# Two-layer trunk: SwiGLU blocks, chunked spatial gating, stick-breaking attention

A Trainium2 kernel in Tile, and a series of changes to it. Each change is traced through the code, then its result is given.

The kernel keeps the residual stream transposed in `xT` and streams every projection weight block through `Weights`: `nc.sync` loads a block into a `raw` tile (seven slots), and ScalarE and VectorE split it into a float32r high part and a low part (nine slots each). `mm3` adds three matmuls per product into PSUM banks of the `pg` and `py` pools, four banks each. `Rms` computes the norm factor next to the first matmuls, and the factor is applied to their results as `rb`, `rT` or `zscale`. Attention multiplies sigmoid weights by suffix products made with a scan. Tile orders readers behind writers and hands out slots, and `keep_in_program_order` additionally pins chosen instructions.

## The reference

~~~python
import math
import jax, jax.numpy as jnp
from jax import lax
import numpy as np
D_MODEL = 1024
BATCH = 1
SEQ = 256
DEPTH = 2
N_A = DEPTH // 2
N_B = DEPTH - N_A
D_FF = ((8 * D_MODEL // 3 + 127) // 128) * 128
FFN_RES_SCALE = 0.5
D_A = 2 * D_MODEL
CHUNK = 128
SGU_GROUPS = 8
SGU_GROUP_DIM = D_A // SGU_GROUPS
SB_HEADS = 16
SB_HEAD_DIM = D_MODEL // SB_HEADS
SB_KV_HEADS = 4
SB_GROUP = SB_HEADS // SB_KV_HEADS
Q_BLOCK = 128
NORM_EPS = 1e-6
LN_EPS = 1e-5
kernel_name = "yoco_gmlp_stickbreak_macaron"
def rms_norm(x, g):
    xf = x.astype(jnp.float32)
    y = xf * lax.rsqrt(jnp.mean(xf * xf, axis=-1, keepdims=True) + NORM_EPS)
    return (y * g.astype(jnp.float32)).astype(x.dtype)
def layer_norm(x, g, b):
    xf = x.astype(jnp.float32)
    mu = jnp.mean(xf, axis=-1, keepdims=True)
    xc = xf - mu
    var = jnp.mean(xc * xc, axis=-1, keepdims=True)
    y = xc * lax.rsqrt(var + LN_EPS) * g.astype(jnp.float32) + b.astype(jnp.float32)
    return y.astype(x.dtype)
def swiglu(h, w_in, w_out):
    gu = h @ w_in
    gate, up = jnp.split(gu, 2, axis=-1)
    return (jax.nn.silu(gate) * up) @ w_out
def chunked_sgu(h, w_in, ln_g, ln_b, w_s, b_s, w_out):
    B, S, _ = h.shape
    z = jax.nn.gelu(h @ w_in)
    u, v = jnp.split(z, 2, axis=-1)
    v = layer_norm(v, ln_g, ln_b)
    v = v.reshape(B, S // CHUNK, CHUNK, SGU_GROUPS, SGU_GROUP_DIM)
    causal = jnp.tril(jnp.ones((CHUNK, CHUNK), dtype=w_s.dtype))
    ws = w_s * causal[None]
    v = jnp.einsum('gts,bnsgc->bntgc', ws, v) + b_s.T[None, None, :, :, None]
    v = v.reshape(B, S, D_A)
    return (u * v) @ w_out
def stick_breaking_attention(q, k, v):
    B, S = q.shape[0], q.shape[1]
    nb = S // Q_BLOCK
    scale = 1.0 / math.sqrt(SB_HEAD_DIM)
    qf = (q.astype(jnp.float32) * scale).reshape(B, nb, Q_BLOCK, SB_KV_HEADS, SB_GROUP, SB_HEAD_DIM)
    qf = jnp.moveaxis(qf, 1, 0)
    kf = k.astype(jnp.float32)
    vf = v.astype(jnp.float32)
    key_pos = jnp.arange(S)
    def one_block(args):
        qb, bi = args
        q_pos = bi * Q_BLOCK + jnp.arange(Q_BLOCK)
        mask = key_pos[None, :] < q_pos[:, None]
        z = jnp.einsum('bqkgd,bskd->bkgqs', qb, kf)
        log_1m_beta = jnp.where(mask, jax.nn.log_sigmoid(-z), 0.0)
        rev = lax.cumsum(log_1m_beta, axis=4, reverse=True)
        excl = jnp.concatenate([rev[..., 1:], jnp.zeros_like(rev[..., :1])], axis=-1)
        a = jnp.where(mask, jnp.exp(jax.nn.log_sigmoid(z) + excl), 0.0)
        o = jnp.einsum('bkgqs,bskd->bqkgd', a, vf)
        return o.reshape(B, Q_BLOCK, SB_HEADS * SB_HEAD_DIM)
    o = lax.map(one_block, (qf, jnp.arange(nb)))
    o = jnp.moveaxis(o, 0, 1).reshape(B, S, SB_HEADS * SB_HEAD_DIM)
    return o.astype(q.dtype)
def setup_inputs(seed: int = 0) -> dict:
    key = jax.random.key(seed)
    ks = jax.random.split(key, 20)
    f32 = jnp.float32
    nrm = lambda k, shape, fan_in: jax.random.normal(k, shape, f32) * (fan_in ** -0.5)
    gain = lambda k, shape: 1.0 + 0.02 * jax.random.normal(k, shape, f32)
    HD = SB_HEADS * SB_HEAD_DIM
    KVD = SB_KV_HEADS * SB_HEAD_DIM
    return {
        "x": jax.random.normal(ks[0], (BATCH, SEQ, D_MODEL), f32),
        "ffn_norm": gain(ks[1], (DEPTH, 2, D_MODEL)),
        "ffn_w_in": nrm(ks[2], (DEPTH, 2, D_MODEL, 2 * D_FF), D_MODEL),
        "ffn_w_out": nrm(ks[3], (DEPTH, 2, D_FF, D_MODEL), D_FF),
        "mix_norm": gain(ks[4], (DEPTH, D_MODEL)),
        "a_w_in": nrm(ks[5], (N_A, D_MODEL, 2 * D_A), D_MODEL),
        "a_ln_g": gain(ks[6], (N_A, D_A)),
        "a_ln_b": 0.02 * jax.random.normal(ks[7], (N_A, D_A), f32),
        "a_w_s": 0.5 * nrm(ks[8], (N_A, SGU_GROUPS, CHUNK, CHUNK), CHUNK),
        "a_b_s": gain(ks[9], (N_A, SGU_GROUPS, CHUNK)),
        "a_w_out": nrm(ks[10], (N_A, D_A, D_MODEL), D_A),
        "kv_norm": gain(ks[11], (D_MODEL,)),
        "w_kv": nrm(ks[12], (D_MODEL, 2 * KVD), D_MODEL),
        "b_w_q": nrm(ks[13], (N_B, D_MODEL, HD), D_MODEL),
        "b_w_o": nrm(ks[14], (N_B, HD, D_MODEL), HD),
        "final_norm": gain(ks[15], (D_MODEL,)),
    }
def reference(x, ffn_norm, ffn_w_in, ffn_w_out, mix_norm, a_w_in, a_ln_g, a_ln_b, a_w_s,
              a_b_s, a_w_out, kv_norm, w_kv, b_w_q, b_w_o, final_norm):
    B, S, _ = x.shape
    k_shared = None
    v_shared = None
    for i in range(DEPTH):
        if i == N_A:
            kv = rms_norm(x, kv_norm) @ w_kv
            k_flat, v_flat = jnp.split(kv, 2, axis=-1)
            k_shared = k_flat.reshape(B, S, SB_KV_HEADS, SB_HEAD_DIM)
            v_shared = v_flat.reshape(B, S, SB_KV_HEADS, SB_HEAD_DIM)
        x = x + FFN_RES_SCALE * swiglu(rms_norm(x, ffn_norm[i, 0]), ffn_w_in[i, 0], ffn_w_out[i, 0])
        h = rms_norm(x, mix_norm[i])
        if i < N_A:
            x = x + chunked_sgu(h, a_w_in[i], a_ln_g[i], a_ln_b[i], a_w_s[i], a_b_s[i], a_w_out[i])
        else:
            j = i - N_A
            q = (h @ b_w_q[j]).reshape(B, S, SB_HEADS, SB_HEAD_DIM)
            x = x + stick_breaking_attention(q, k_shared, v_shared) @ b_w_o[j]
        x = x + FFN_RES_SCALE * swiglu(rms_norm(x, ffn_norm[i, 1]), ffn_w_in[i, 1], ffn_w_out[i, 1])
    return rms_norm(x, final_norm)
_drawn_inputs = setup_inputs
def setup_inputs(seed=0):
    import zlib
    import numpy as np
    out = dict(_drawn_inputs(seed))
    spreads = {}
    factors = {'ffn_norm': 3.791,
     'mix_norm': 4.031,
     'a_ln_g': 33.464,
     'a_ln_b': 32.377,
     'a_b_s': 5.034,
     'kv_norm': 21.57,
     'final_norm': 8.105}
    for name, (base, spread) in spreads.items():
        noise = np.random.default_rng([zlib.crc32(name.encode()), seed]).standard_normal(out[name].shape)
        drawn = base * np.exp(spread * noise) if base else spread * noise
        out[name] = __import__('jax').numpy.asarray(drawn.astype(out[name].dtype))
    for name, factor in factors.items():
        out[name] = (out[name] * factor).astype(out[name].dtype)
    return out
~~~

## The kernel

This version passes the check below.

~~~python
from contextlib import ExitStack
import concourse.bass as bass
import concourse.tile as tile
from concourse import mybir
from concourse.masks import make_identity
from concourse._compat import with_exitstack
F32 = mybir.dt.float32
F32R = mybir.dt.float32r
I32 = mybir.dt.int32
AF = mybir.ActivationFunctionType
ALU = mybir.AluOpType
PSUM = bass.MemoryType.PSUM
P = 128
T = 256
D = 1024
KC = D // P
DFF = 2816
NPAIR = DFF // 256
DA = 2048
UNIT = 1024
RMS_EPS = 1e-6
LN_EPS = 1e-5
RAW_AHEAD = 7
SPLIT_AHEAD = 5
WARM = 6, 10
ATT_STEPS = (
    "z0 p0 q2 z1 t0 z2 p1 v0 p2 t1 z3 v1 t2 q3 p3 z4 p4 y o0 z5 v2 "
    "t3 o1 p5 z6 v3 p6 t4 o2 z7 v4 t5 o3 p7 v5 t6 o4 v6 t7 o5 v7 o6 o7"
)
class Weights:
    def __init__(self, tc, raw_pool, hi_pool, lo_pool):
        self.nc = tc.nc
        self.keep_order = tc.keep_in_program_order
        self.strict = False
        self.behind = 0
        self.piece = UNIT
        self.pools = raw_pool, hi_pool, lo_pool
        self.sources = []
        self.places = []
        self.raw = {}
        self.parts = {}
        self.loaded = 0
        self.split = 0
    def add(self, source, place=0):
        self.sources.append(source)
        self.places.append(place)
        return len(self.sources) - 1
    def order(self, ins):
        return self.keep_order(ins) if self.strict else ins
    def run_to(self, load, split):
        nc = self.nc
        while self.loaded < min(load, len(self.sources)):
            i = self.loaded
            raw = self.pools[0].tile([P, UNIT], F32, tag="raw", name=f"raw{i}")
            src = self.sources[i]
            view = raw if len(src.shape) == 2 else raw.rearrange("p (k c) -> p k c", k=src.shape[1])
            nc.sync.dma_start(view, src)
            self.raw[i] = raw
            self.loaded += 1
        while self.split < min(split, len(self.sources)):
            i = self.split
            raw = self.raw.pop(i)
            hi, lo = (
                pool.tile([P, UNIT + 32], F32R, tag=f"w{p}", name=f"w{p}{i}")[:, self.places[i] : self.places[i] + UNIT]
                for pool, p in zip(self.pools[1:], ("hi", "lo"))
            )
            for c in range(0, UNIT, self.piece):
                cc = slice(c, c + self.piece)
                ins = nc.scalar.copy(hi[:, cc], raw[:, cc])
                self.order(ins)
                ins = nc.vector.tensor_sub(lo[:, cc], raw[:, cc], hi[:, cc].bitcast(F32))
                self.order(ins)
                if self.behind:
                    self.keep_order(ins)
                    self.behind -= 1
            self.parts[i] = hi, lo
            self.split += 1
    def get(self, i, inner):
        self.run_to(i + 1 + RAW_AHEAD, i + 1 + min(SPLIT_AHEAD, 2 + i // 2))
        hi, lo = self.parts.pop(i)
        if inner == UNIT:
            return hi, lo
        return tuple(t.rearrange("p (k c) -> p k c", c=inner) for t in (hi, lo))
@with_exitstack
def trunk(
    ctx: ExitStack,
    tc: tile.TileContext,
    x,
    ffn_norm,
    ffn_w_in,
    ffn_w_out,
    mix_norm,
    a_w_in,
    a_ln_g,
    a_ln_b,
    a_w_s,
    a_b_s,
    a_w_out,
    kv_norm,
    w_kv,
    b_w_q,
    b_w_o,
    final_norm,
    out,
):
    nc = tc.nc
    x = x[0]
    out = out[0]
    def gap(name, size):
        pool = ctx.enter_context(tc.tile_pool(name=name, bufs=1))
        pool.tile([P, size // 4], F32, name=f"{name}t")
    const = ctx.enter_context(tc.tile_pool(name="const", bufs=1))
    act = ctx.enter_context(tc.tile_pool(name="act", bufs=1))
    gap("gapw", 32)
    rawp = ctx.enter_context(tc.tile_pool(name="rawp", bufs=7))
    hip = ctx.enter_context(tc.tile_pool(name="hip", bufs=9))
    lop = ctx.enter_context(tc.tile_pool(name="lop", bufs=9))
    gap("gaph", 128)
    hp = ctx.enter_context(tc.tile_pool(name="hp", bufs=4))
    scr = ctx.enter_context(tc.tile_pool(name="scr", bufs=8))
    small = ctx.enter_context(tc.tile_pool(name="small", bufs=3))
    pg = ctx.enter_context(tc.tile_pool(name="pg", bufs=4, space=PSUM))
    py = ctx.enter_context(tc.tile_pool(name="py", bufs=4, space=PSUM))
    def gbank(name):
        return pg.tile([P, 512], F32, tag="pg", name=name)
    def ybank(name):
        return py.tile([P, 512], F32, tag="py", name=name)
    def scratch(name, width=512):
        return scr.tile([P, width], F32, tag="scr", name=name, padded_shape=[P, 516])
    def mm3(o, a, b, first, last):
        (ah, al), (bh, bl) = a, b
        nc.tensor.matmul(o, al, bh, start=first, stop=False, skip_group_check=True)
        nc.tensor.matmul(o, ah, bl, start=False, stop=False, skip_group_check=True)
        nc.tensor.matmul(o, ah, bh, start=False, stop=last, skip_group_check=True)
    def split(o_hi, o_lo, src):
        nc.scalar.copy(o_hi, src)
        nc.vector.tensor_sub(o_lo, src, o_hi.bitcast(F32))
    U_STEPS = [("in", 0), ("in", 1)]
    for j in range(2, 8):
        U_STEPS += [("in", j), ("mix", j - 2)]
        if j >= 3:
            U_STEPS += [("out", j - 3)]
    U_STEPS += [("mix", 6), ("out", 5), ("mix", 7), ("out", 6), ("out", 7)]
    W = Weights(tc, rawp, hip, lop)
    def cols(w, c0, kh):
        return w[kh * 512 : (kh + 1) * 512, c0 : c0 + 256].rearrange("(k p) c -> p k c", p=P)
    def rows(w, r0):
        return w[r0 : r0 + P, :]
    def plan_in_out(n, ins, w_out):
        steps = {}
        for j in range(n + 1):
            if j < n:
                steps["in", j] = [[W.add(cols(w, c0 + 256 * j, kh)) for w, c0 in ins] for kh in range(2)]
            if j:
                steps["out", j - 1] = [W.add(rows(w_out, 256 * (j - 1) + P * m), 16) for m in range(2)]
        return steps
    def plan_ffn(i, s):
        return plan_in_out(NPAIR, [(ffn_w_in[i, s], 0), (ffn_w_in[i, s], DFF)], ffn_w_out[i, s])
    plan00 = plan_ffn(0, 0)
    plan_v = [[W.add(cols(a_w_in[0], DA + 256 * j, kh)) for kh in range(2)] for j in range(8)]
    plan_u = {}
    for step in U_STEPS:
        kind, j = step
        if kind == "in":
            plan_u[step] = [W.add(cols(a_w_in[0], 256 * j, kh)) for kh in range(2)]
        elif kind == "out":
            plan_u[step] = [W.add(rows(a_w_out[0], 256 * j + P * m), 16) for m in range(2)]
    plan01 = plan_ffn(0, 1)
    plan_kv = [[W.add(cols(w_kv, 256 * j, kh)) for kh in range(2)] for j in range(2)]
    plan10 = plan_ffn(1, 0)
    plan_q = [[W.add(cols(b_w_q[0], 256 * j, kh)) for kh in range(2)] for j in range(4)]
    plan_o = [W.add(rows(b_w_o[0], P * b), 16) for b in range(8)]
    plan11 = plan_ffn(1, 1)
    xin = {}
    for hf in range(2):
        for tt in range(2):
            xin[tt, hf] = scratch(f"xin{tt}{hf}")
            nc.sync.dma_start(xin[tt, hf], x[tt * P : (tt + 1) * P, hf * 512 : (hf + 1) * 512])
        W.run_to(2 + 2 * hf, 0)
    ROWS = [[("ffn", ffn_norm.rearrange("a b (c p) -> (a b c) p", p=P))]]
    ROWS.append(
        [
            ("mix", mix_norm.rearrange("a (c p) -> (a c) p", p=P)),
            ("kv", kv_norm.rearrange("(c p) -> c p", p=P)),
            ("lng", a_ln_g.rearrange("a (c p) -> (a c) p", p=P)),
            ("lnb", a_ln_b.rearrange("a (c p) -> (a c) p", p=P)),
        ]
    )
    gT = [const.tile([P, sum(a.shape[0] for _, a in r)], F32, name=f"gT{i}") for i, r in enumerate(ROWS)]
    rowsb = [const.tile([t.shape[1], P], F32, name=f"rows{i}") for i, t in enumerate(gT)]
    gain_at = {}
    for i, group in enumerate(ROWS):
        r0 = 0
        for name, ap in group:
            n = ap.shape[0]
            gain_at[name] = gT[i], r0
            r0 += n
    def load_gains(i):
        for name, ap in ROWS[i]:
            r0 = gain_at[name][1]
            nc.scalar.dma_start(rowsb[i][r0 : r0 + ap.shape[0], :], ap)
    load_gains(0)
    ident = const.tile([P, P], F32, name="ident")
    make_identity(nc, ident)
    ones = const.tile([P, P], F32, name="ones")
    nc.vector.memset(ones, 1.0)
    table = const.tile([P, 1], F32, name="table")
    nc.scalar.activation(table, ones[:, :1], AF.Silu)
    def warm_up(n):
        bank = gbank("warm")
        for _ in range(n):
            W.order(nc.tensor.matmul(bank[:, :P], ones, ones, start=True, stop=True))
    def transpose_gains(i):
        n = gT[i].shape[1]
        pgain = gbank(f"pgain{i}")
        nc.tensor.transpose(pgain[:, :n], rowsb[i], ident[:n, :n])
        nc.vector.tensor_copy(gT[i], pgain[:, :n])
    def gain(name, i):
        t, c = gain_at[name]
        return t[:, c + i : c + i + 1]
    xT = act.tile([P, KC, T], F32, name="xT")
    xnh = act.tile([P, KC, T], F32R, name="xnh")
    xnl = act.tile([P, KC, T], F32R, name="xnl")
    acc = act.tile([P, T], F32, name="acc")
    rT = act.tile([P, 2], F32, name="rT")
    spare = act.tile([P, P + 1 + 2 * (T + 1)], F32, name="spare", padded_shape=[P, 672])
    rb = spare[:, :T]
    diag = spare[:, T : 2 * T].rearrange("p (n t) -> p n t", n=2)
    def prepare(d, gains, sq=True):
        for (name, i), h, l in gains:
            g = gain(name, i * KC + d)
            W.order(nc.scalar.activation(h[:, d, :], xT[:, d, :], AF.Copy, scale=g))
            W.order(
                nc.vector.scalar_tensor_tensor(
                    l[:, d, :], xT[:, d, :], g, h[:, d, :].bitcast(F32), ALU.mult, ALU.subtract
                )
            )
        if sq:
            square(d)
    def square(d):
        if d == 0:
            nc.scalar.activation(acc, xT[:, d, :], AF.Square)
        else:
            s = scratch(f"sq{d}", T)
            nc.scalar.activation(s, xT[:, d, :], AF.Square)
            nc.gpsimd.tensor_add(acc, acc, s)
    eps = const.tile([P, 1], F32, name="eps", padded_shape=[P, 32])
    nc.vector.memset(eps, RMS_EPS)
    def newton(o, root, v, w):
        nc.vector.reciprocal(o, root)
        nc.vector.tensor_mul(w, o, o)
        nc.vector.scalar_tensor_tensor(w, w, -0.5, v, ALU.mult, ALU.mult)
        nc.vector.scalar_tensor_tensor(o, w, 1.5, o, ALU.add, ALU.mult)
    class Rms:
        def __init__(self, tag):
            self.tag = tag
        def columns(self):
            self.bank = ybank(f"pst{self.tag}")
            p = self.bank[:, T : T + 2]
            for tt in range(2):
                nc.tensor.matmul(
                    p[:, tt : tt + 1], acc[:, tt * P : (tt + 1) * P], ones[:, :1], start=True, stop=True
                )
            v = small.tile([P, 2], F32, tag="var", name=f"var{self.tag}")
            w = small.tile([P, 2], F32, tag="root", name=f"root{self.tag}")
            nc.scalar.activation(w, p, AF.Sqrt, scale=1.0 / D, bias=eps)
            tc.keep_in_program_order(nc.vector.tensor_scalar(v, p, 1.0 / D, RMS_EPS, ALU.mult, ALU.add))
            newton(rT, w, v, w)
            for tt in range(2):
                if self.tag != "m1":
                    nc.vector.tensor_scalar_mul(diag[:, tt, :], ident, rT[:, tt : tt + 1])
            W.behind = 1
        def rows(self):
            nc.tensor.matmul(self.bank[:, :T], ones, diag, start=True, stop=True)
            nc.scalar.copy(rb, self.bank[:, :T])
            W.strict = False
    def load_x(hf):
        for d in range(hf * 4, hf * 4 + 4):
            ptr = ybank(f"ptr{d}")
            for tt in range(2):
                W.order(
                    nc.tensor.transpose(
                        ptr[:, tt * P : (tt + 1) * P], xin[tt, hf][:, (d % 4) * P : (d % 4 + 1) * P], ident
                    )
                )
            if d % 2:
                W.order(nc.vector.tensor_copy(xT[:, d, :], ptr[:, :T]))
            else:
                W.order(nc.scalar.copy(xT[:, d, :], ptr[:, :T]))
        for d in range(hf * 4, hf * 4 + 4):
            prepare(d, [(("ffn", 0), xnh, xnl)], False)
            if d % 2 == 0:
                s = scratch(f"sqx{d}", T) if d else acc
                nc.gpsimd.tensor_mul(s, xT[:, d, :], xT[:, d, :])
                if d:
                    nc.gpsimd.tensor_add(acc, acc, s)
            if d == 2:
                W.piece = 512
                W.run_to(0, 1)
                W.piece = UNIT
        W.run_to(0, 2)
        for d in range(hf * 4 + 1, hf * 4 + 4, 2):
            square(d)
    W.strict = True
    warm_up(WARM[0])
    transpose_gains(0)
    load_x(0)
    warm_up(WARM[1])
    def bc2(ap):
        return ap.unsqueeze(1).broadcast_to([P, 2, ap.shape[1]])
    def pair(ap):
        return ap.rearrange("p (m t) -> p m t", m=2)
    class Residual:
        def __init__(self, tag):
            self.banks = [ybank(f"y{tag}{i}") for i in range(4)]
        def at(self, d):
            return self.banks[d // 2][:, (d % 2) * T : (d % 2 + 1) * T]
        def add(self, w, h, first, last, ds=range(KC)):
            for d in ds:
                mm3(
                    self.at(d), tuple(t[:, d * P : (d + 1) * P] for t in w), h, first and d % 2 == 0, last
                )
    def close(y, tail, head, scale, gains):
        w, h = tail[0]
        y.add(w, h, False, False, range(head))
        for d in range(KC):
            for n, (w, h) in enumerate(tail):
                if n or d >= head:
                    y.add(w, h, False, n == len(tail) - 1, [d])
            nc.vector.scalar_tensor_tensor(
                xT[:, d, :], y.at(d), scale, xT[:, d, :], ALU.mult, ALU.add
            )
            prepare(d, gains)
    def project(outs, ids, xs, mid={}, by_bank=False):
        groups = []
        for kh in range(2):
            group = [(kh, b, i) for b, i in zip(outs, ids[kh])]
            groups += [[g] for g in group] if by_bank else [group]
        for n, group in enumerate(groups):
            ws = [(kh, b, W.get(i, 256)) for kh, b, i in group]
            for k4 in range(4):
                for kh, b, w in ws:
                    k = kh * 4 + k4
                    for m in range(2):
                        mm3(
                            b[:, m * T : (m + 1) * T],
                            tuple(t[:, k4, m * P : (m + 1) * P] for t in w),
                            tuple(t[:, k, :] for t in xs),
                            k == 0 and m == 0,
                            k == KC - 1,
                        )
            if n + 1 in mid:
                mid[n + 1]()
    def project_rows(o, ids, xs, mid={}):
        for kh in range(2):
            w = W.get(ids[kh], 256)
            for k4 in range(4):
                k = kh * 4 + k4
                for tt in range(2):
                    mm3(
                        o[:, tt * T : (tt + 1) * T],
                        tuple(t[:, k, tt * P : (tt + 1) * P] for t in xs),
                        tuple(t[:, k4, :] for t in w),
                        k == 0 and tt == 0,
                        k == KC - 1,
                    )
            if kh + 1 in mid:
                mid[kh + 1]()
    XN = (xnh, xnl)
    def ffn_in(tag, j, ids, mid={}, by_bank=False):
        banks = [gbank(f"g{tag}_{j}"), gbank(f"u{tag}_{j}")]
        project(banks, ids, XN, mid, by_bank)
        gs = scratch(f"gs{tag}_{j}")
        us = scratch(f"us{tag}_{j}")
        nc.vector.tensor_mul(pair(gs), pair(banks[0]), bc2(rb))
        nc.scalar.activation(gs, gs, AF.Silu)
        nc.vector.tensor_mul(pair(us), pair(banks[1]), bc2(rb))
        nc.vector.tensor_mul(us, us, gs)
        hh = hp.tile([P, 512], F32R, tag="hh", name=f"hh{tag}_{j}")
        hl = hp.tile([P, 512], F32R, tag="hl", name=f"hl{tag}_{j}")
        split(hh, hl, us)
        return hh, hl
    def chunk(h, m):
        return tuple(t[:, m * T : (m + 1) * T] for t in h)
    def ffn(tag, plan, gains, mid={}, by_bank=False, extra={}):
        hs = {0: ffn_in(tag, 0, plan["in", 0], mid, by_bank), 1: ffn_in(tag, 1, plan["in", 1])}
        y = Residual(tag)
        for j in range(NPAIR - 2):
            h = hs.pop(j)
            for m in range(2):
                y.add(W.get(plan["out", j][m], UNIT), chunk(h, m), j == 0 and m == 0, False)
            if j in extra:
                extra[j]()
            hs[j + 2] = ffn_in(tag, j + 2, plan["in", j + 2])
        tail = [
            (W.get(plan["out", j][m], UNIT), chunk(hs[j], m)) for j in (NPAIR - 2, NPAIR - 1) for m in range(2)
        ]
        y.add(*tail[0], False, False)
        close(y, tail[1:], 6, 0.5, gains)
    sgu = ExitStack()
    sg = sgu.enter_context(tc.tile_pool(name="sgu", bufs=1))
    wsT = sg.tile([P, 8, P], F32, name="wsT")
    bias = sg.tile([P, 16, P], F32, name="bias")
    wsbs = sg.tile([P, 2, UNIT], F32, tag="vsb", name="wsbs", padded_shape=[P, 2, DA])
    def load_spatial():
        load_gains(1)
        nc.sync.dma_start(
            wsbs[:, 0, :].rearrange("t (g s) -> t g s", g=8), a_w_s[0].rearrange("g t s -> t g s")
        )
        nc.sync.dma_start(
            wsbs[:, 1, :], a_b_s[0].rearrange("g t -> (g t)").unsqueeze(0).broadcast_to([P, UNIT])
        )
    ws3 = wsbs[:, 0, :].rearrange("t (g s) -> t g s", g=8)
    def spatial_weights(hf):
        gg = slice(hf * 4, hf * 4 + 4)
        nc.gpsimd.affine_select(
            ws3[:, gg],
            ws3[:, gg],
            pattern=[[0, 4], [-1, P]],
            compare_op=ALU.is_ge,
            fill=0.0,
            base=0,
            channel_multiplier=1,
        )
        pt = gbank(f"pws{hf}")
        for g in range(4):
            nc.tensor.transpose(pt[:, g * P : (g + 1) * P], ws3[:, hf * 4 + g, :], ident)
        nc.vector.tensor_copy(wsT[:, gg, :], pt.rearrange("s (g t) -> s g t", g=4))
    def spatial_bias(hf):
        pr = gbank(f"prs{hf}")
        nc.tensor.matmul(pr, ones, wsT[:, hf * 4 : hf * 4 + 4, :], start=True, stop=True)
        for c in range(hf * 8, hf * 8 + 8):
            g = c // 2
            nc.vector.scalar_tensor_tensor(
                bias[:, c, :],
                pr[:, (g % 4) * P : (g % 4 + 1) * P],
                gain("lnb", c),
                wsbs[:, 1, g * P : (g + 1) * P],
                ALU.mult,
                ALU.add,
            )
    norm = Rms("x")
    ffn(
        "a",
        plan00,
        [(("mix", 0), xnh, xnl)],
        {1: lambda: load_x(1), 3: norm.columns, 4: norm.rows},
        True,
        {
            0: load_spatial,
            2: lambda: transpose_gains(1),
            3: lambda: spatial_weights(0),
            4: lambda: spatial_weights(1),
            5: lambda: spatial_bias(0),
            6: lambda: spatial_bias(1),
        },
    )
    vsb = sg.tile([P, 2, DA], F32, tag="vsb", name="vsb")
    stats = small.tile([P, 2, 8, 6], F32, tag="bn", name="bn", bufs=1)
    def v_out(j, bank):
        for tt in range(2):
            o = vsb[:, tt, 256 * j : 256 * (j + 1)]
            nc.scalar.activation(
                o, bank[:, tt * T : (tt + 1) * T], AF.Gelu_apprx_tanh, scale=rT[:, tt : tt + 1]
            )
            nc.vector.bn_stats(stats[:, tt, j, :], o)
    first = [gbank(f"v{j}") for j in range(2)]
    norm = Rms("m0")
    project_rows(first[0], plan_v[0], XN, {2: norm.columns})
    project_rows(first[1], plan_v[1], XN, {2: norm.rows})
    for j in range(2):
        v_out(j, first[j])
    for j in range(2, 8):
        bank = gbank(f"v{j}")
        project_rows(bank, plan_v[j], XN)
        v_out(j, bank)
    mv = small.tile([P, 2, 2], F32, tag="mv", name="mv", bufs=1)
    for tt in range(2):
        nc.vector.bn_aggr(mv[:, tt, :], stats[:, tt, :, :])
    lv = small.tile([P, 2], F32, tag="var", name="lv")
    nc.vector.tensor_scalar_add(lv, mv[:, :, 1], LN_EPS)
    lr = small.tile([P, 2], F32, tag="lr", name="lr")
    lw = small.tile([P, 2], F32, tag="lw", name="lw")
    nc.scalar.activation(lw, lv, AF.Sqrt)
    newton(lr, lw, lv, lw)
    for hf in range(2):
        for tt in range(2):
            o = vsb[:, tt, hf * 1024 : (hf + 1) * 1024]
            nc.vector.tensor_scalar(o, o, mv[:, tt, 0:1], lr[:, tt : tt + 1], ALU.subtract, ALU.mult)
    def u_in(j):
        bank = gbank(f"uu{j}")
        project([bank], [[i] for i in plan_u["in", j]], XN)
        u = sg.tile([P, 512], F32, tag="u", name=f"usb{j}", bufs=4)
        nc.vector.tensor_mul(pair(u), pair(bank), bc2(rb))
        nc.scalar.activation(u, u, AF.Gelu_apprx_tanh)
        return u
    def mix(j, u):
        bank = gbank(f"mix{j}")
        s = scratch(f"mx{j}")
        for m in range(2):
            c = 2 * j + m
            for n in range(2):
                nc.tensor.matmul(
                    bank[:, m * T + n * P : m * T + (n + 1) * P],
                    vsb[:, n, c * P : (c + 1) * P],
                    wsT[:, j, :],
                    start=True,
                    stop=True,
                )
            nc.vector.scalar_tensor_tensor(
                s[:, m * T : (m + 1) * T].rearrange("p (n t) -> p n t", n=2),
                bank[:, m * T : (m + 1) * T].rearrange("p (n t) -> p n t", n=2),
                gain("lng", c),
                bc2(bias[:, c, :]),
                ALU.mult,
                ALU.add,
            )
        nc.vector.tensor_mul(s, s, u)
        hh = hp.tile([P, 512], F32R, tag="hh", name=f"hhs{j}")
        hl = hp.tile([P, 512], F32R, tag="hl", name=f"hls{j}")
        split(hh, hl, s)
        return hh, hl
    us = {}
    hs = {}
    y = Residual("s")
    tail = []
    for kind, j in U_STEPS:
        if kind == "in":
            us[j] = u_in(j)
        elif kind == "mix":
            hs[j] = mix(j, us.pop(j))
        else:
            h = hs.pop(j)
            for m in range(2):
                w = W.get(plan_u["out", j][m], UNIT)
                if (j, m) < (7, 0):
                    y.add(w, chunk(h, m), j == 0 and m == 0, False)
                else:
                    tail.append((w, chunk(h, m)))
    close(y, tail, 0, 1.0, [(("ffn", 1), xnh, xnl)])
    sgu.close()
    att = ExitStack()
    at = att.enter_context(tc.tile_pool(name="att", bufs=1))
    at.tile([P, 8], F32, name="gapk")
    kz = [at.tile([P, 4, 2, T], F32R, name=f"kz{p}") for p in "hl"]
    vd = [at.tile([P, 2, 4, 2, 64], F32R, name=f"vd{p}") for p in "hl"]
    at.tile([P, 16], F32, name="gapx")
    xkh = at.tile([P, KC, T], F32R, tag="bigh", name="xkh")
    xkl = at.tile([P, KC, T], F32R, tag="bigl", name="xkl")
    for t in kz:
        nc.gpsimd.memset(t.bitcast(F32), 0.0)
    laterf = at.tile([P, 2, P], F32, name="laterf")
    later = at.tile([P, 2, P], F32R, name="later")
    identr = at.tile([P, P], F32R, name="identr")
    nc.gpsimd.memset(laterf, 0.0)
    nc.gpsimd.affine_select(
        laterf, laterf, pattern=[[0, 2], [-1, P]], compare_op=ALU.is_gt, fill=-(2.0**100), base=0, channel_multiplier=1
    )
    nc.gpsimd.tensor_copy(later, laterf)
    nc.gpsimd.tensor_copy(identr, ident)
    norm = Rms("f1")
    ffn("b", plan01, [(("kv", 0), xkh, xkl), (("ffn", 2), xnh, xnl)], {1: norm.columns, 2: norm.rows})
    XK = (xkh, xkl)
    bank = gbank("kT")
    norm = Rms("f2")
    project([bank], [[i] for i in plan_kv[0]], XK, {2: norm.columns})
    vbank = gbank("v")
    project_rows(vbank, plan_kv[1], XK, {2: norm.rows})
    kf = scratch("kf")
    nc.vector.tensor_mul(pair(kf), pair(bank), bc2(rb))
    for r in range(2):
        rr = slice(r * 64, (r + 1) * 64)
        split(kz[0][rr, r::2, r, :], kz[1][rr, r::2, r, :], pair(kf)[rr])
        oo = slice((1 - r) * 64, (2 - r) * 64)
        for t in kz:
            nc.gpsimd.dma_start(t[oo, r::2, 1 - r, :].bitcast(F32), t[rr, r::2, r, :].bitcast(F32))
    vf = scratch("vf")
    for tt in range(2):
        nc.vector.tensor_scalar_mul(
            vf[:, tt * T : (tt + 1) * T], vbank[:, tt * T : (tt + 1) * T], rT[:, tt : tt + 1]
        )
        src = vf[:, tt * T : (tt + 1) * T].rearrange("p (h e) -> p h e", h=4)
        for r in range(2):
            split(vd[0][:, tt, :, r, :], vd[1][:, tt, :, r, :], src)
    ffn("c", plan10, [(("mix", 1), xnh, xnl)])
    zscale = [at.tile([P, 2], F32, name=f"zscale{n}") for n in "pn"]
    oT = [at.tile([P, KC, T], F32R, tag=f"big{p}", name=f"oT{p}") for p in "hl"]
    def q_out(j, bank):
        qh = hp.tile([P, 512], F32R, tag="hh", name=f"qh{j}")
        ql = hp.tile([P, 512], F32R, tag="hl", name=f"ql{j}")
        split(qh, ql, bank)
        return qh, ql
    def q_in(j):
        bank = ybank(f"q{j}")
        project([bank], [[i] for i in plan_q[j]], XN)
        return q_out(j, bank)
    def weights_of(b, q):
        kv = b // 2
        m = b % 2
        got = []
        for tt in range(2):
            S = P * (tt + 1)
            bank = gbank(f"z{b}_{tt}")
            z = bank[:, : 2 * S].rearrange("p (h s) -> p h s", h=2)
            mm3(
                z,
                tuple(t[:, m * T + tt * P : m * T + (tt + 1) * P] for t in q),
                tuple(t[:, kv, :, :S] for t in kz),
                True,
                False,
            )
            nc.tensor.matmul(z[:, :, S - P : S], identr, later, start=False, stop=True, skip_group_check=True)
            beta = scratch(f"beta{b}_{tt}", 2 * S).rearrange("p (h s) -> p h s", h=2)
            keep = scratch(f"keep{b}_{tt}", 2 * (S + 1)).rearrange("p (h s) -> p h s", h=2)
            nc.gpsimd.memset(keep[:, :, S : S + 1], 0.0)
            nc.scalar.activation(keep[:, :, :S], z, AF.Sigmoid, scale=zscale[1][:, tt : tt + 1])
            nc.scalar.activation(beta, z, AF.Sigmoid, scale=zscale[0][:, tt : tt + 1])
            got.append((beta, keep))
        return got
    def products_of(got):
        for tt, (beta, keep) in enumerate(got):
            S = P * (tt + 1)
            rev = keep.rearrange("p h s -> p (h s)")[:, ::-1]
            r0 = 0 if tt == 0 else P + 1
            nc.vector.tensor_tensor_scan(
                rev, rev, spare[:, r0 : r0 + 2 * (S + 1)], 0.0, ALU.mult, ALU.add
            )
            (nc.vector if tt else nc.gpsimd).tensor_mul(beta, beta, keep[:, :, 1 : S + 1])
        return [beta for beta, _ in got]
    def transposed(b, a):
        t0 = gbank(f"at0_{b}")
        t1 = gbank(f"at1_{b}")
        for h in range(2):
            nc.tensor.transpose(t0[:, h * T : h * T + P], a[0][:, h, :], ident)
            nc.tensor.transpose(t0[:, h * T + P : (h + 1) * T], a[1][:, h, :P], ident)
            nc.tensor.transpose(t1[:, h * P : (h + 1) * P], a[1][:, h, P:], ident)
        a0 = [hp.tile([P, 512], F32R, tag=f"h{p}", name=f"a0{p}{b}") for p in "hl"]
        a1 = [hp.tile([P, T], F32R, tag=f"a1{p}", name=f"a1{p}{b}", bufs=2) for p in "hl"]
        split(a0[0], a0[1], t0)
        split(a1[0], a1[1], t1[:, :T])
        return a0, a1
    def values_of(b, a0, a1):
        kv = b // 2
        bank = gbank(f"o{b}")
        mm3(bank, tuple(t[:, 0, kv, :, :] for t in vd), tuple(a0), True, False)
        mm3(
            pair(bank)[:, :, P:],
            tuple(t[:, 1, kv, :, :] for t in vd),
            tuple(t.rearrange("p (h t) -> p h t", h=2) for t in a1),
            False,
            True,
        )
        of = scratch(f"of{b}", T)
        for r in range(2):
            rr = slice(r * 64, (r + 1) * 64)
            nc.scalar.copy(of[rr, :], bank[rr, r * T : (r + 1) * T])
        split(oT[0][:, b, :], oT[1][:, b, :], of)
    qs, es, aw, at2 = {}, {}, {}, {}
    norm = Rms("m1")
    first = [ybank(f"q{j}") for j in range(2)]
    project([first[0]], [[i] for i in plan_q[0]], XN, {2: norm.columns})
    project([first[1]], [[i] for i in plan_q[1]], XN)
    for t, s in zip(zscale, (0.125, -0.125)):
        nc.vector.tensor_scalar_mul(t, rT, s)
    nc.scalar.activation(table, zscale[0][:, :1], AF.Sigmoid)
    for j in range(2):
        qs[j] = q_out(j, first[j])
    y = None
    tail = []
    nc.gpsimd.memset(spare, 0.0)
    for c in (0, P + 1, P + 1 + T + 1):
        nc.gpsimd.memset(spare[:, c : c + 1], 1.0)
    def att_step(kind, b):
        if kind == "q":
            qs[b] = q_in(b)
        elif kind == "z":
            es[b] = weights_of(b, qs[b // 2])
        elif kind == "p":
            aw[b] = products_of(es.pop(b))
        elif kind == "t":
            at2[b] = transposed(b, aw.pop(b))
        elif kind == "v":
            values_of(b, *at2.pop(b))
        elif kind == "o":
            w = W.get(plan_o[b], UNIT)
            h = (oT[0][:, b, :], oT[1][:, b, :])
            if b < 6:
                y.add(w, h, b == 0, False)
            else:
                tail.append((w, h))
    for step in ATT_STEPS.split():
        if step == "y":
            y = Residual("o")
        else:
            att_step(step[0], int(step[1]))
    close(y, tail, 0, 1.0, [(("ffn", 3), xnh, xnl)])
    att.close()
    fin = ctx.enter_context(tc.tile_pool(name="fin", bufs=1))
    gf = fin.tile([P, D], F32, name="gf")
    nc.sync.dma_start(gf, final_norm.unsqueeze(0).broadcast_to([P, D]))
    xo = fin.tile([P, 2, D], F32, name="xo")
    def back():
        for tt in range(2):
            for hf in range(2):
                bank = gbank(f"xb{tt}{hf}")
                for c in range(4):
                    nc.tensor.transpose(
                        bank[:, c * P : (c + 1) * P], xT[:, hf * 4 + c, tt * P : (tt + 1) * P], ident
                    )
                nc.scalar.copy(xo[:, tt, hf * 512 : (hf + 1) * 512], bank)
    norm = Rms("f3")
    hs = {0: ffn_in("d", 0, plan11["in", 0], {1: norm.columns, 2: norm.rows}), 1: ffn_in("d", 1, plan11["in", 1])}
    back()
    banks = [ybank(f"yo{i}") for i in range(4)]
    def out_add(w, h, first, last, tts):
        for tt in tts:
            for hf in range(2):
                mm3(
                    banks[tt * 2 + hf],
                    tuple(t[:, tt * P : (tt + 1) * P] for t in h),
                    tuple(t[:, hf * 512 : (hf + 1) * 512] for t in w),
                    first,
                    last,
                )
    for j in range(NPAIR - 2):
        h = hs.pop(j)
        for m in range(2):
            out_add(W.get(plan11["out", j][m], UNIT), chunk(h, m), j == 0 and m == 0, False, range(2))
        hs[j + 2] = ffn_in("d", j + 2, plan11["in", j + 2])
    tail = [
        (W.get(plan11["out", j][m], UNIT), chunk(hs[j], m)) for j in (NPAIR - 2, NPAIR - 1) for m in range(2)
    ]
    out_add(*tail[0], False, False, range(2))
    pieces = [slice(512, 768), slice(0, 512), slice(768, 1024)]
    for tt in range(2):
        ss = small.tile([P, 3], F32, tag="ss", name=f"ss{tt}")
        v = small.tile([P, 3], F32, tag="fv", name=f"fv{tt}")
        for i, cc in enumerate(pieces):
            bank = banks[tt * 2 + cc.start // 512][:, cc.start % 512 : cc.start % 512 + cc.stop - cc.start]
            for n, (w, h) in enumerate(tail[1:]):
                mm3(
                    bank,
                    tuple(t[:, tt * P : (tt + 1) * P] for t in h),
                    tuple(t[:, cc] for t in w),
                    False,
                    n == 2,
                )
            o = xo[:, tt, cc]
            nc.vector.scalar_tensor_tensor(o, bank, 0.5, o, ALU.mult, ALU.add)
            junk = scratch(f"junk{tt}{i}", cc.stop - cc.start)
            nc.scalar.activation(junk, o, AF.Square, accum_out=ss[:, i : i + 1])
            nc.gpsimd.tensor_mul(o, o, gf[:, cc])
            nc.vector.scalar_tensor_tensor(
                v[:, i : i + 1], ss[:, i : i + 1], 1.0 / D, v[:, i - 1 : i] if i else eps, ALU.mult, ALU.add
            )
        r = small.tile([P, 2], F32, tag="fr", name=f"fr{tt}")
        root = small.tile([P, 1], F32, tag="fw", name=f"fw{tt}")
        nc.scalar.activation(root, v[:, 2:3], AF.Sqrt)
        newton(r[:, 0:1], root, v[:, 2:3], r[:, 1:2])
        for i, cc in enumerate(pieces):
            o = xo[:, tt, cc]
            if i == 1:
                nc.vector.tensor_scalar_mul(o, o, r[:, 0:1])
            else:
                nc.scalar.mul(o, o, r[:, 0:1])
        for hf in range(2):
            cc = slice(hf * 512, (hf + 1) * 512)
            nc.sync.dma_start(out[tt * P : (tt + 1) * P, cc], xo[:, tt, cc])
_INS = ['x', 'ffn_norm', 'ffn_w_in', 'ffn_w_out', 'mix_norm', 'a_w_in', 'a_ln_g', 'a_ln_b', 'a_w_s',
        'a_b_s', 'a_w_out', 'kv_norm', 'w_kv', 'b_w_q', 'b_w_o', 'final_norm']
_OUTS = [((1, T, D), 'float32')]
def kernel(**inputs):
    import numpy as _np
    import concourse.bacc as _bacc
    import concourse.tile as _tile
    from concourse import mybir as _mybir
    from concourse.bass_utils import run_bass_kernel_spmd as _run
    nc = _bacc.Bacc("TRN2", target_bir_lowering=False, num_devices=1, dynamic_dma_scratch_size=8192)
    arrays, args = {}, []
    for name in _INS:
        a = _np.ascontiguousarray(inputs[name])
        arrays[f"in_{name}_dram"] = a
        args.append(nc.dram_tensor(f"in_{name}_dram", a.shape, _mybir.dt.from_np(a.dtype), kind="ExternalInput").ap())
    for i, (shape, dtype) in enumerate(_OUTS):
        dt = _mybir.dt.from_np(_np.dtype(dtype))
        args.append(nc.dram_tensor(f"out_{i}_dram", shape, dt, kind="ExternalOutput").ap())
    with _tile.TileContext(nc) as tc:
        trunk(tc, *args)
    r = _run(nc, [arrays], core_ids=[0])
    got = tuple(r.results[0][f"out_{i}_dram"] for i in range(len(_OUTS)))
    return got[0]
~~~

## The check

Each version is built for the chip and then run in the instruction-level simulator with its race detector on. The run must end, and the outputs must be finite and agree with the reference within bounds. A version can fail by a data race (a PSUM bank conflict among them), a semaphore race, a deadlock, NaN or inf, wrong values, a read of memory that it has not written, or a refusal by the build. The simulator fills memory that was never written with NaN and refuses most reads of bytes that still belong to an earlier tile. Tile gives a tile its slot at its first write; tiles of one tag take their slots in the order in which the code first writes them, while other ready work may be reordered; a deadlock over slots is found when the kernel is built.

## Change 1, to the kernel above

~~~diff
--- before.py
+++ after.py
@@ -32,6 +32,7 @@
         self.nc = tc.nc
         self.keep_order = tc.keep_in_program_order
         self.strict = False
+        self.gate = None
         self.behind = 0
         self.piece = UNIT
         self.pools = raw_pool, hi_pool, lo_pool
@@ -41,6 +42,7 @@
         self.parts = {}
         self.loaded = 0
         self.split = 0
+        self.done = 0
     def add(self, source, place=0):
         self.sources.append(source)
         self.places.append(place)
@@ -54,27 +56,40 @@
             raw = self.pools[0].tile([P, UNIT], F32, tag="raw", name=f"raw{i}")
             src = self.sources[i]
             view = raw if len(src.shape) == 2 else raw.rearrange("p (k c) -> p k c", k=src.shape[1])
-            nc.sync.dma_start(view, src)
+            if i == 1 and self.gate is not None:
+                nc.gpsimd.tensor_copy(raw[:1, :1], self.gate[:1, :1])
+            self.order(nc.sync.dma_start(view, src))
             self.raw[i] = raw
             self.loaded += 1
         while self.split < min(split, len(self.sources)):
             i = self.split
-            raw = self.raw.pop(i)
-            hi, lo = (
-                pool.tile([P, UNIT + 32], F32R, tag=f"w{p}", name=f"w{p}{i}")[:, self.places[i] : self.places[i] + UNIT]
-                for pool, p in zip(self.pools[1:], ("hi", "lo"))
-            )
-            for c in range(0, UNIT, self.piece):
-                cc = slice(c, c + self.piece)
-                ins = nc.scalar.copy(hi[:, cc], raw[:, cc])
-                self.order(ins)
-                ins = nc.vector.tensor_sub(lo[:, cc], raw[:, cc], hi[:, cc].bitcast(F32))
-                self.order(ins)
-                if self.behind:
-                    self.keep_order(ins)
-                    self.behind -= 1
-            self.parts[i] = hi, lo
+            if i not in self.parts:
+                self.begin(i)
+            for c in range(self.done, UNIT, self.piece):
+                self.split_part(i, slice(c, c + self.piece))
+            self.done = 0
+            self.raw.pop(i)
             self.split += 1
+    def begin(self, i):
+        hi, lo = (
+            pool.tile([P, UNIT + 32], F32R, tag=f"w{p}", name=f"w{p}{i}")[:, self.places[i] : self.places[i] + UNIT]
+            for pool, p in zip(self.pools[1:], ("hi", "lo"))
+        )
+        self.parts[i] = hi, lo
+    def split_part(self, i, cc):
+        nc = self.nc
+        raw = self.raw[i]
+        hi, lo = self.parts[i]
+        self.order(nc.scalar.copy(hi[:, cc], raw[:, cc]))
+        ins = nc.vector.tensor_sub(lo[:, cc], raw[:, cc], hi[:, cc].bitcast(F32))
+        self.order(ins)
+        if self.behind:
+            self.keep_order(ins)
+            self.behind -= 1
+    def first_half(self):
+        self.begin(0)
+        self.split_part(0, slice(0, UNIT // 2))
+        self.done = UNIT // 2
     def get(self, i, inner):
         self.run_to(i + 1 + RAW_AHEAD, i + 1 + min(SPLIT_AHEAD, 2 + i // 2))
         hi, lo = self.parts.pop(i)
@@ -171,11 +186,15 @@
     plan_q = [[W.add(cols(b_w_q[0], 256 * j, kh)) for kh in range(2)] for j in range(4)]
     plan_o = [W.add(rows(b_w_o[0], P * b), 16) for b in range(8)]
     plan11 = plan_ffn(1, 1)
+    W.strict = True
     xin = {}
     for hf in range(2):
         for tt in range(2):
             xin[tt, hf] = scratch(f"xin{tt}{hf}")
-            nc.sync.dma_start(xin[tt, hf], x[tt * P : (tt + 1) * P, hf * 512 : (hf + 1) * 512])
+            ins = nc.sync.dma_start(xin[tt, hf], x[tt * P : (tt + 1) * P, hf * 512 : (hf + 1) * 512])
+            W.order(ins)
+        if hf == 0:
+            W.gate = xin[0, 0]
         W.run_to(2 + 2 * hf, 0)
     ROWS = [[("ffn", ffn_norm.rearrange("a b (c p) -> (a b c) p", p=P))]]
     ROWS.append(
@@ -198,7 +217,9 @@
     def load_gains(i):
         for name, ap in ROWS[i]:
             r0 = gain_at[name][1]
-            nc.scalar.dma_start(rowsb[i][r0 : r0 + ap.shape[0], :], ap)
+            ins = nc.scalar.dma_start(rowsb[i][r0 : r0 + ap.shape[0], :], ap)
+            if i:
+                tc.keep_in_program_order(ins)
     load_gains(0)
     ident = const.tile([P, P], F32, name="ident")
     make_identity(nc, ident)
@@ -294,14 +315,15 @@
                 nc.gpsimd.tensor_mul(s, xT[:, d, :], xT[:, d, :])
                 if d:
                     nc.gpsimd.tensor_add(acc, acc, s)
-            if d == 2:
+            if d == 0:
+                W.first_half()
+            elif d == 2:
                 W.piece = 512
                 W.run_to(0, 1)
                 W.piece = UNIT
         W.run_to(0, 2)
         for d in range(hf * 4 + 1, hf * 4 + 4, 2):
             square(d)
-    W.strict = True
     warm_up(WARM[0])
     transpose_gains(0)
     load_x(0)
@@ -404,6 +426,7 @@
     wsbs = sg.tile([P, 2, UNIT], F32, tag="vsb", name="wsbs", padded_shape=[P, 2, DA])
     def load_spatial():
         load_gains(1)
+        tc.keep_in_program_order(nc.gpsimd.memset(wsbs[:1, :, :1], 0.0))
         nc.sync.dma_start(
             wsbs[:, 0, :].rearrange("t (g s) -> t g s", g=8), a_w_s[0].rearrange("g t s -> t g s")
         )
@@ -549,7 +572,7 @@
     xkl = at.tile([P, KC, T], F32R, tag="bigl", name="xkl")
     for t in kz:
         nc.gpsimd.memset(t.bitcast(F32), 0.0)
-    laterf = at.tile([P, 2, P], F32, name="laterf")
+    laterf = scratch("laterf", T).rearrange("p (n s) -> p n s", n=2)
     later = at.tile([P, 2, P], F32R, name="later")
     identr = at.tile([P, P], F32R, name="identr")
     nc.gpsimd.memset(laterf, 0.0)
~~~

The change pins start-up loads, later gain loads and a new `wsbs` memset in program order, gates `raw1` behind `xin[0, 0]`, splits weight 0 in two calls and moves `laterf` into `scratch`. Two things are to be checked: whether every pinned load finds a `raw` slot released by earlier instructions, and whether `first_half` and `run_to` together write all columns of weight 0.

The pool `rawp` has `bufs=7`, and `W.strict` stays true from the start-up loads until `rows` clears it after the fourth group of `ffn_in("a", 0, ...)`. Start-up loads `raw0` to `raw3`; the `W.get` calls for weights 0 to 3 load up to `raw7`, `raw8`, `raw9` and `raw10`. The first seven tiles take empty slots. `raw7` and `raw8` reuse those of `raw0` and `raw1`, both split in `load_x(0)`. `raw9` and `raw10` reuse those of `raw2` and `raw3`, split in the calls for weights 0 and 1. Each release precedes its load. The copy into `raw1` needs only the earlier load of `xin[0, 0]`. The pinned memset opens `wsbs`, the first tile of its tag.

At `d == 0`, `first_half` writes columns 0 to 511 and sets `self.done` to 512. At `d == 2`, `self.piece` is 512, so the loop in `run_to` writes exactly 512 to 1023, then resets `self.done` and pops `raw0`. All 1024 columns are written before `W.get` returns weight 0. `laterf` occupies one of eight `scr` slots until `nc.gpsimd.tensor_copy(later, laterf)`, its last reader.

Verdict: it passes the check.

Result: the version passed the check.

## Change 2, on top of change 1

~~~diff
--- before.py
+++ after.py
@@ -58,7 +58,7 @@
             view = raw if len(src.shape) == 2 else raw.rearrange("p (k c) -> p k c", k=src.shape[1])
             if i == 1 and self.gate is not None:
                 nc.gpsimd.tensor_copy(raw[:1, :1], self.gate[:1, :1])
-            self.order(nc.sync.dma_start(view, src))
+            nc.sync.dma_start(view, src)
             self.raw[i] = raw
             self.loaded += 1
         while self.split < min(split, len(self.sources)):
@@ -179,22 +179,18 @@
         if kind == "in":
             plan_u[step] = [W.add(cols(a_w_in[0], 256 * j, kh)) for kh in range(2)]
         elif kind == "out":
-            plan_u[step] = [W.add(rows(a_w_out[0], 256 * j + P * m), 16) for m in range(2)]
+            plan_u[step] = [W.add(rows(a_w_out[0], 256 * j + P * m)) for m in range(2)]
     plan01 = plan_ffn(0, 1)
     plan_kv = [[W.add(cols(w_kv, 256 * j, kh)) for kh in range(2)] for j in range(2)]
     plan10 = plan_ffn(1, 0)
     plan_q = [[W.add(cols(b_w_q[0], 256 * j, kh)) for kh in range(2)] for j in range(4)]
-    plan_o = [W.add(rows(b_w_o[0], P * b), 16) for b in range(8)]
+    plan_o = [W.add(rows(b_w_o[0], P * b)) for b in range(8)]
     plan11 = plan_ffn(1, 1)
-    W.strict = True
     xin = {}
     for hf in range(2):
         for tt in range(2):
             xin[tt, hf] = scratch(f"xin{tt}{hf}")
-            ins = nc.sync.dma_start(xin[tt, hf], x[tt * P : (tt + 1) * P, hf * 512 : (hf + 1) * 512])
-            W.order(ins)
-        if hf == 0:
-            W.gate = xin[0, 0]
+            nc.sync.dma_start(xin[tt, hf], x[tt * P : (tt + 1) * P, hf * 512 : (hf + 1) * 512])
         W.run_to(2 + 2 * hf, 0)
     ROWS = [[("ffn", ffn_norm.rearrange("a b (c p) -> (a b c) p", p=P))]]
     ROWS.append(
@@ -324,6 +320,7 @@
         W.run_to(0, 2)
         for d in range(hf * 4 + 1, hf * 4 + 4, 2):
             square(d)
+    W.strict = True
     warm_up(WARM[0])
     transpose_gains(0)
     load_x(0)
@@ -426,7 +423,6 @@
     wsbs = sg.tile([P, 2, UNIT], F32, tag="vsb", name="wsbs", padded_shape=[P, 2, DA])
     def load_spatial():
         load_gains(1)
-        tc.keep_in_program_order(nc.gpsimd.memset(wsbs[:1, :, :1], 0.0))
         nc.sync.dma_start(
             wsbs[:, 0, :].rearrange("t (g s) -> t g s", g=8), a_w_s[0].rearrange("g t s -> t g s")
         )
~~~

The change unpins the start-up loads, never sets `W.gate`, drops the `wsbs` memset and places the `a_w_out` and `b_w_o` parts at column 0. Two things are to be checked: whether the `xin`, `raw` and `wsbs` loads still precede their readers and get slots without the pinned order, and whether matmuls read exactly the columns of `hi` and `lo` that the split wrote.

Each `xin` tile is written by its `nc.sync.dma_start` and read by the transposes of `load_x`; each `raw` tile is written by its load and read by `split_part`; `wsbs` is written by two loads and read in `spatial_weights` and `spatial_bias`. Tile orders each reader behind its writer, pinned or not. The four `xin` tiles take four of eight `scr` slots. `raw0` to `raw6` fill seven slots, and `raw7`, loaded in `W.get` for weight 0, follows both halves of split 0 in `load_x(0)`. `wsbs` is the first tile of tag `vsb`, so its loads find an empty slot even if moved early. With `self.gate` left at None, `raw1` has its load as only writer.

`begin` cuts `hi` and `lo` at `self.places[i]` and stores those views in `self.parts`. `split_part` writes through the views and `get` returns the same views. With place 0 they are columns 0 to 1023 of 1056, written whole in one piece of `UNIT`. `Residual.add` reads `d * P` to `(d + 1) * P` for d up to 7, again 0 to 1023, so no unwritten column is read.

Verdict: it passes the check.

Result: the version passed the check.

## Change 3, on top of change 1

~~~diff
--- before.py
+++ after.py
@@ -58,7 +58,7 @@
             view = raw if len(src.shape) == 2 else raw.rearrange("p (k c) -> p k c", k=src.shape[1])
             if i == 1 and self.gate is not None:
                 nc.gpsimd.tensor_copy(raw[:1, :1], self.gate[:1, :1])
-            self.order(nc.sync.dma_start(view, src))
+            nc.sync.dma_start(view, src)
             self.raw[i] = raw
             self.loaded += 1
         while self.split < min(split, len(self.sources)):
@@ -186,13 +186,11 @@
     plan_q = [[W.add(cols(b_w_q[0], 256 * j, kh)) for kh in range(2)] for j in range(4)]
     plan_o = [W.add(rows(b_w_o[0], P * b), 16) for b in range(8)]
     plan11 = plan_ffn(1, 1)
-    W.strict = True
     xin = {}
     for hf in range(2):
         for tt in range(2):
             xin[tt, hf] = scratch(f"xin{tt}{hf}")
-            ins = nc.sync.dma_start(xin[tt, hf], x[tt * P : (tt + 1) * P, hf * 512 : (hf + 1) * 512])
-            W.order(ins)
+            nc.sync.dma_start(xin[tt, hf], x[tt * P : (tt + 1) * P, hf * 512 : (hf + 1) * 512])
         if hf == 0:
             W.gate = xin[0, 0]
         W.run_to(2 + 2 * hf, 0)
@@ -324,6 +322,7 @@
         W.run_to(0, 2)
         for d in range(hf * 4 + 1, hf * 4 + 4, 2):
             square(d)
+    W.strict = True
     warm_up(WARM[0])
     transpose_gains(0)
     load_x(0)
@@ -426,7 +425,6 @@
     wsbs = sg.tile([P, 2, UNIT], F32, tag="vsb", name="wsbs", padded_shape=[P, 2, DA])
     def load_spatial():
         load_gains(1)
-        tc.keep_in_program_order(nc.gpsimd.memset(wsbs[:1, :, :1], 0.0))
         nc.sync.dma_start(
             wsbs[:, 0, :].rearrange("t (g s) -> t g s", g=8), a_w_s[0].rearrange("g t s -> t g s")
         )
@@ -630,24 +628,28 @@
                 tuple(t[:, m * T + tt * P : m * T + (tt + 1) * P] for t in q),
                 tuple(t[:, kv, :, :S] for t in kz),
                 True,
-                False,
+                True,
             )
-            nc.tensor.matmul(z[:, :, S - P : S], identr, later, start=False, stop=True, skip_group_check=True)
             beta = scratch(f"beta{b}_{tt}", 2 * S).rearrange("p (h s) -> p h s", h=2)
             keep = scratch(f"keep{b}_{tt}", 2 * (S + 1)).rearrange("p (h s) -> p h s", h=2)
-            nc.gpsimd.memset(keep[:, :, S : S + 1], 0.0)
-            nc.scalar.activation(keep[:, :, :S], z, AF.Sigmoid, scale=zscale[1][:, tt : tt + 1])
-            nc.scalar.activation(beta, z, AF.Sigmoid, scale=zscale[0][:, tt : tt + 1])
+            nc.gpsimd.memset(keep[:, :, S : S + 1], 1.0)
+            nc.scalar.activation(keep[:, :, :S], z, AF.Sigmoid, scale=-1.0)
+            nc.scalar.activation(beta, z, AF.Sigmoid)
             got.append((beta, keep))
+        for tt, (beta, keep) in enumerate(got):
+            S = P * (tt + 1)
+            for t, fill in ((keep, 1.0), (beta, 0.0)):
+                dg = t[:, :, S - P : S]
+                nc.gpsimd.affine_select(
+                    dg, dg, pattern=[[0, 2], [-1, P]], compare_op=ALU.is_gt, fill=fill, base=0, channel_multiplier=1
+                )
         return got
     def products_of(got):
         for tt, (beta, keep) in enumerate(got):
             S = P * (tt + 1)
-            rev = keep.rearrange("p h s -> p (h s)")[:, ::-1]
-            r0 = 0 if tt == 0 else P + 1
-            nc.vector.tensor_tensor_scan(
-                rev, rev, spare[:, r0 : r0 + 2 * (S + 1)], 0.0, ALU.mult, ALU.add
-            )
+            for h in range(2):
+                rev = keep[:, h, :S][:, ::-1]
+                nc.vector.tensor_tensor_scan(rev, rev, rev, 1.0, ALU.mult, ALU.bypass)
             (nc.vector if tt else nc.gpsimd).tensor_mul(beta, beta, keep[:, :, 1 : S + 1])
         return [beta for beta, _ in got]
     def transposed(b, a):
@@ -673,11 +675,9 @@
             False,
             True,
         )
-        of = scratch(f"of{b}", T)
         for r in range(2):
             rr = slice(r * 64, (r + 1) * 64)
-            nc.scalar.copy(of[rr, :], bank[rr, r * T : (r + 1) * T])
-        split(oT[0][:, b, :], oT[1][:, b, :], of)
+            split(oT[0][rr, b, :], oT[1][rr, b, :], bank[rr, r * T : (r + 1) * T])
     qs, es, aw, at2 = {}, {}, {}, {}
     norm = Rms("m1")
     first = [ybank(f"q{j}") for j in range(2)]
~~~

The change masks `keep` and `beta` with `affine_select` instead of a matmul, uses constant sigmoid scales, scans per head, splits the output from `bank` and unpins the start-up loads. Two things are to be checked: whether the sigmoid arguments carry the 1/8 and `rT` factors of the reference, and whether masked diagonal entries become 1 in `keep` and 0 in `beta` before the scan.

`prepare` puts `xT` times the gain into `XN`, with no norm factor, and `q_out` splits `bank` as it stands. `kf` carries `rb`, which is the factor of the keys' own norm. The query's factor reached the scores only through `zscale`, which is `rT` times 0.125 and -0.125. Now the activations use `scale=-1.0` and no scale, and `zscale` feeds only the one-column activation into `table`. The reference takes q from the normalised `h` and multiplies by 1/sqrt(64) = 1/8, so every sigmoid argument here is the right one times 8 / `rT` of its row.

With `rT` equal to 1, a true argument of 1 should give `beta` 0.73 and `keep` 0.27; an argument of 8 gives 0.9997 and 0.0003. The scan carries such `keep` values into the weights of all earlier keys.

The masks do hold: both `affine_select` calls test p - s > 0 on columns S - P to S, put 1.0 into `keep` and 0.0 into `beta` elsewhere, and precede `products_of`. The unmasked weights are wrong and flow through `oT` into `xT` and the output.

Verdict: it gives wrong values.

Result: the version gave wrong values.

~~~text
output 0 (1, 256, 1024): relative error 4.366e-02 (under 2e-2 is asked for); farthest at (0, 132, 245): 27.740238189697266 for 22.950469970703125
~~~

## Change 4, on top of change 1

~~~diff
--- before.py
+++ after.py
@@ -58,7 +58,7 @@
             view = raw if len(src.shape) == 2 else raw.rearrange("p (k c) -> p k c", k=src.shape[1])
             if i == 1 and self.gate is not None:
                 nc.gpsimd.tensor_copy(raw[:1, :1], self.gate[:1, :1])
-            self.order(nc.sync.dma_start(view, src))
+            nc.sync.dma_start(view, src)
             self.raw[i] = raw
             self.loaded += 1
         while self.split < min(split, len(self.sources)):
@@ -121,16 +121,11 @@
     nc = tc.nc
     x = x[0]
     out = out[0]
-    def gap(name, size):
-        pool = ctx.enter_context(tc.tile_pool(name=name, bufs=1))
-        pool.tile([P, size // 4], F32, name=f"{name}t")
     const = ctx.enter_context(tc.tile_pool(name="const", bufs=1))
     act = ctx.enter_context(tc.tile_pool(name="act", bufs=1))
-    gap("gapw", 32)
     rawp = ctx.enter_context(tc.tile_pool(name="rawp", bufs=7))
     hip = ctx.enter_context(tc.tile_pool(name="hip", bufs=9))
     lop = ctx.enter_context(tc.tile_pool(name="lop", bufs=9))
-    gap("gaph", 128)
     hp = ctx.enter_context(tc.tile_pool(name="hp", bufs=4))
     scr = ctx.enter_context(tc.tile_pool(name="scr", bufs=8))
     small = ctx.enter_context(tc.tile_pool(name="small", bufs=3))
@@ -167,7 +162,7 @@
             if j < n:
                 steps["in", j] = [[W.add(cols(w, c0 + 256 * j, kh)) for w, c0 in ins] for kh in range(2)]
             if j:
-                steps["out", j - 1] = [W.add(rows(w_out, 256 * (j - 1) + P * m), 16) for m in range(2)]
+                steps["out", j - 1] = [W.add(rows(w_out, 256 * (j - 1) + P * m)) for m in range(2)]
         return steps
     def plan_ffn(i, s):
         return plan_in_out(NPAIR, [(ffn_w_in[i, s], 0), (ffn_w_in[i, s], DFF)], ffn_w_out[i, s])
@@ -186,13 +181,11 @@
     plan_q = [[W.add(cols(b_w_q[0], 256 * j, kh)) for kh in range(2)] for j in range(4)]
     plan_o = [W.add(rows(b_w_o[0], P * b), 16) for b in range(8)]
     plan11 = plan_ffn(1, 1)
-    W.strict = True
     xin = {}
     for hf in range(2):
         for tt in range(2):
             xin[tt, hf] = scratch(f"xin{tt}{hf}")
-            ins = nc.sync.dma_start(xin[tt, hf], x[tt * P : (tt + 1) * P, hf * 512 : (hf + 1) * 512])
-            W.order(ins)
+            nc.sync.dma_start(xin[tt, hf], x[tt * P : (tt + 1) * P, hf * 512 : (hf + 1) * 512])
         if hf == 0:
             W.gate = xin[0, 0]
         W.run_to(2 + 2 * hf, 0)
@@ -324,6 +317,7 @@
         W.run_to(0, 2)
         for d in range(hf * 4 + 1, hf * 4 + 4, 2):
             square(d)
+    W.strict = True
     warm_up(WARM[0])
     transpose_gains(0)
     load_x(0)
@@ -426,7 +420,6 @@
     wsbs = sg.tile([P, 2, UNIT], F32, tag="vsb", name="wsbs", padded_shape=[P, 2, DA])
     def load_spatial():
         load_gains(1)
-        tc.keep_in_program_order(nc.gpsimd.memset(wsbs[:1, :, :1], 0.0))
         nc.sync.dma_start(
             wsbs[:, 0, :].rearrange("t (g s) -> t g s", g=8), a_w_s[0].rearrange("g t s -> t g s")
         )
~~~

The change removes the two `gap` pools, places FFN output weights at column 0, unpins the start-up loads and drops the `wsbs` memset. Two things are to be checked: whether the copy from `W.gate` into `raw1` lands before the load that overwrites it without pinned order, and whether every tile and weight slice stays within its own memory once the padding and offsets are gone.

`W.gate` is set to `xin[0, 0]` before `W.run_to(2, 0)`, so at i = 1 the code first issues `nc.gpsimd.tensor_copy(raw[:1, :1], self.gate[:1, :1])` and then `nc.sync.dma_start(view, src)`. Both write element (0, 0) of one tile, so Tile keeps the load behind the copy as a write after a write, with no pin involved. The copy needs only the load of `xin[0, 0]`, which needs only an empty `scr` slot, so no circle arises. `view` is 4 by 256, all 1024 columns, so the load replaces the copied element before the split reads it.

The tiles in `gap` are never written or read; removing 32 and 128 bytes per partition only moves later pools, each still with its own range. Both sizes are multiples of 4, so float32 starts stay aligned as the Trainium skill page "SBUF — State Buffer" requires. At place 0 the output weights occupy columns 0 to 1023 of 1056; `begin`, `split_part` and `get` share that view, and `y.add` and `out_add` slice it up to 1024. `wsbs` keeps its two loads as full writers of the halves read.

Verdict: it passes the check.

Result: the version passed the check.
